# A change to a kernel

A Trainium2 kernel in raw Bass. Each change is traced through the code before it is run; then its result is given, and at the end why.

## The inputs

From the reference program:

~~~python
D_MODEL = 1024
BATCH = 1
SEQ = 512
DEPTH = 2
GRID_W = 64
CTX_LEN = 256
NORM_EPS = 1e-6
NA_HEADS = 8
NA_HEAD_DIM = 64
NA_WIDTH = NA_HEADS * NA_HEAD_DIM
NA_MAX_ROWS = 8
NA_COLS = 16
HY_WIDTH = D_MODEL - NA_WIDTH
HY_ORDER = 2
HY_SHORT = 3
HY_EMB = 33
HY_BANDS = (HY_EMB - 1) // 2
HY_FFN = 64
HY_MIN_DECAY = math.log(1e-2) / 1.5
HY_MAX_DECAY = math.log(1e-2) / 0.3
EVEN_IN = 3 * NA_WIDTH + (HY_ORDER + 1) * HY_WIDTH
RW_HEAD = 64
RW_HEADS = D_MODEL // RW_HEAD
RW_DECAY_LORA = 64
RW_AAA_LORA = 64
RW_GATE_LORA = 160
RW_GN_EPS = 64e-5
FFN_HIDDEN = -(-8 * D_MODEL // (3 * 256)) * 256
N_EVEN = (DEPTH + 1) // 2
N_ODD = DEPTH // 2
kernel_name = 'hybrid_natten_hyena_rwkv7_dit'
~~~

The reference program's inputs, by name, type and shape:

~~~text
x: float32 [1, 512, 1024]
c: float32 [1, 1024]
ctx: float32 [1, 256, 1024]
c_ctx: float32 [1024]
mod_w: float32 [2, 1024, 6144]
mod_b: float32 [2, 6144]
norm_g: float32 [2, 4, 1024]
ffn_w1: float32 [2, 1024, 2816]
ffn_w3: float32 [2, 1024, 2816]
ffn_w2: float32 [2, 2816, 1024]
mix_w_in: float32 [1, 1024, 3072]
mix_w_out: float32 [1, 1024, 1024]
na_rpb: float32 [1, 8, 15, 31]
hy_short_w: float32 [1, 3, 1536]
hy_short_b: float32 [1, 1536]
hy_pos_w1: float32 [1, 33, 64]
hy_pos_b1: float32 [1, 64]
hy_pos_w2: float32 [1, 64, 64]
hy_pos_b2: float32 [1, 64]
hy_pos_w3: float32 [1, 64, 2048]
hy_sin_freq: float32 [1, 64]
hy_skip: float32 [1, 2, 512]
rw_mu: float32 [1, 6, 1024]
rw_w_rkv: float32 [1, 3, 1024, 1024]
rw_w_o: float32 [1, 1024, 1024]
rw_w0: float32 [1, 2, 1024]
rw_w1: float32 [1, 2, 1024, 64]
rw_w2: float32 [1, 2, 64, 1024]
rw_a0: float32 [1, 2, 1024]
rw_a1: float32 [1, 2, 1024, 64]
rw_a2: float32 [1, 2, 64, 1024]
rw_g1: float32 [1, 1024, 160]
rw_g2: float32 [1, 160, 1024]
rw_k_k: float32 [1, 1024]
rw_k_a: float32 [1, 1024]
rw_r_k: float32 [1, 2, 16, 64]
rw_ln_w: float32 [1, 1024]
rw_ln_b: float32 [1, 1024]
~~~

## The kernel

This version passes the check below. Parts that the changes do not touch are left out, as marked.

~~~python
import concourse.bass as bass
from concourse import mybir
from contextlib import ExitStack
import numpy as np
import math
F32 = mybir.dt.float32
F32R = mybir.dt.float32r
ALU = mybir.AluOpType
ACT = mybir.ActivationFunctionType
AX_X = mybir.AxisListType.X
D = 1024
L = 512
C = 256
T = L + C
CT = D // 128
F = 2816
FT = F // 128
HALF = T // 2
# ... lines 19 to 27 left out
CH = 64
# ... lines 29 to 36 left out
def shape_constants():
    f4 = np.float32
# ... lines 39 to 51 left out
    for n in (L, C):
# ... lines 53 to 55 left out
        halves = np.concatenate([np.arange(0, n, 2), np.arange(1, n, 2)])
# ... lines 57 to 61 left out
    t["deltas"] = np.tile(np.abs(np.linspace(lo, hi, HW, dtype=f4))[None], (128, 1))
    s, q = np.arange(64)[:, None], np.arange(64)[None, :]
# ... lines 64 to 69 stand in the diff
    t["run"] = run
    t["ident2"] = np.tile(np.eye(64, dtype=f4), (2, 1))
    return t
def hybrid_dit_kernel(nc, a, out):
    ctx = ExitStack()
    with ctx:
        def sb(name, shape, dt=F32):
            return ctx.enter_context(nc.sbuf_tensor(name, shape, dt))
        def sem(name):
            return ctx.enter_context(nc.semaphore(name))
        PS = ctx.enter_context(nc.psum_tensor("PS", [128, 8, 512], F32))
        NROWS = (80, 96, 104, 80)
        PBASE = (0, 80, 176, 280)
# ... lines 83 to 86 left out
        with ExitStack() as places:
            ARENA = [places.enter_context(nc.sbuf_tensor(name, [128, n], F32)) for name, n in (
# ... lines 89 to 104 left out
        PC = sb("PC", [128, sum(NROWS)])
        modT = sb("modT", [128, 2, 48, 2])
        DER = sb("DER", [128, 2, 4, 2, 8])
        small = sb("small", [128, 64])
# ... lines 109 to 111 left out
        def carve(base, sizes):
            views, at = [], 0
            for n in sizes:
                views.append(base[:, at:at + n])
                at += n
            assert at <= base.shape[1], (at, base.shape)
            return views
# ... lines 119 to 123 left out
        SW_COL, SB_COL, SKIP_COL, MU_COL = (PBASE[2] + x for x in (0, 36, 48, 56))
        W0_COL, A0_COL, KK_COL, KA_COL, RK_COL, LNW_COL, LNB_COL = (PBASE[3] + x for x in (0, 16, 32, 40, 48, 64, 72))
        def halves(bank, n=T):
            if n == T:
                return PS[:, bank:bank + 2, 0:HALF]
            return PS[:, bank, 0:n]
        def as_halves(ap, n=T):
            return ap.rearrange("p (h t) -> p h t", h=2) if n == T else ap
# ... lines 132 to 173 left out
        def dense_load(sp, d, first=False):
# ... lines 175 to 222 left out
        def split_first_pe(pe, d, before, tiles_before, slots=2):
# ... lines 224 to 382 left out
        def norm_pe(pe, q, n, before, tiles=range(CT)):
# ... lines 384 to 563 left out
        def queries(tile, u):
            return tile[..., 128 * (u % 6):128 * (u % 6) + 128]
# ... lines 566 to 791 left out
        KR, ARG = carve(hyc[:, 240:1264], [HALF, HALF])
# ... lines 793 to 811 left out
            def done(self, ins, at):
                self.made += 1
                assert self[at] == self.made, at
                ins.then_inc(self.sem, 1)
# ... lines 816 to 1025 left out
            def turned(r, k, bank):
                act.wait_ge(HPE.sem, HPE[f"zt{r}.{k}"])
                HAC.done(nc.scalar.activation(ZTS[r % 2][:, k, :], PS[:, bank, 0:HW], ACT.Copy), f"zt{r}.{k}")
# ... lines 1029 to 1630 left out
        TC = 64
        NCH = T // TC
        NLAT = L // TC
        NX = NCH
        BK = 16
        NBLK = NX * 2 * (TC // BK)
        DEC0 = math.exp(-0.5)
        KDIR, RDIR, V0, V1, KK, KS, SG0, SU0, AA0, KT0, SG1, SU1, AA1, KT1, KM, ENDS, IDENT2, HONES = carve(
# ... lines 1639 to 1646 stand in the diff
        VD, SG, SU, AA, KT, KIN = (V0, V1), (SG0, SG1), (SU0, SU1), (AA0, AA1), (KT0, KT1), (KIN0, KIN1)
        ENDS = ENDS.rearrange("p (b e x) -> p b e x", b=2, e=2)
        RT = RT.rearrange("p (b e t) -> p b e t", b=2, e=2)
# ... lines 1650 to 1655 stand in the diff
        CD = CD.rearrange("p (e h w j t) -> p e h w j t", e=2, h=2, w=2, j=4)
        VTT = VTT.rearrange("p (j c) -> p j c", j=6)
        TOKB, TOKK = (x.rearrange("p (e j c) -> p e j c", e=2, j=6) for x in (TOKB, TOKK))
        XY = XY.rearrange("p (a h j t) -> p a h j t", a=5, h=2, j=6)
        MT, NE = (x.rearrange("p (e w j t) -> p e w j t", e=2, w=2, j=6) for x in (MT, NE))
        RSTEP = RSTEP.rearrange("p (w e j t) -> p w e j t", w=2, e=2, j=4)
        MK = MK.rearrange("p (e a t) -> p e a t", e=2, a=2)
        LV = LV.rearrange("p (e t) -> p e t", e=2)
        BLK, YB, PROD, XB = (x[0:NBLK, :] for x in (BLK, YB, PROD, XB))
# ... lines 1665 to 1671 stand in the diff
        x_back = sem("x_back")
        scan_in = sem("scan_in")
# ... lines 1674 to 1676 left out
        v_in = sem("v_in")
# ... lines 1678 to 1688 stand in the diff
        act_done = sem("act_done")
        pool_done = sem("pool_done")
# ... lines 1691 to 1693 left out
        class Marks(dict):
# ... lines 1695 to 1702 left out
            def done(self, ins, name, n):
                self.made += 1
                assert self[name, n] == self.made, (name, n)
# ... lines 1706 to 1732 stand in the diff
        FRONT_FREE = {"l00": (AC, "t00"), "l01": (AC, "t01"), "l10": (AC, "t10"), "l11": (AC, "t11"),
                      "A_0": (DV, "mA_0"), "A_1": (DV, "mA_1"), "cg": (AC, "gt"), "KD_0": (DV, "mD_0"),
# ... lines 1735 to 1739 left out
        def front_bank(name, n):
            return 4 + 2 * (FRONT_TURN[name, n] % 2)
# ... lines 1742 to 1747 left out
        def here(n):
            return 0 <= n < CT
        def projections_sp(sp, scan):
# ... lines 1751 to 1763 left out
            for t in range(len(PROJECTIONS) - 6, len(PROJECTIONS)):
# ... lines 1765 to 1770 stand in the diff
            g2, g2s = (a["rw_g2"][0, r0:r1, :].rearrange("r (c d) -> c r d", d=128) for r0, r1 in ((0, 128), (128, GLORA)))
# ... lines 1772 to 1788 left out
            sp.dma_start(HONES, a["headones"]).then_inc(hones_in, 16)
# ... lines 1790 to 1795 stand in the diff
            sp.dma_start(RUN, a["run"]).then_inc(scan_in, 16)
            sp.dma_start(MK, a["grammask"]).then_inc(scan_in, 16)
# ... lines 1798 to 1801 left out
            for i, n, c in ROUNDS:
                if here(c) and c:
                    sp.wait_ge(pe_done, PEM["l11", n])
                    lora_of(c)
# ... lines 1806 to 1820 stand in the diff
                        sp.wait_ge(kept_out[slot], 16 * CT)
                    sp.wait_ge(slots_used, 4 * value.base + 3 * CT)
                if here(c) and c:
                    sp.wait_ge(dve_done, DV["accr", n])
                    keys_of(c)
                    queries_of(c)
                    sp.wait_ge(pe_done, PEM["tV", n])
# ... lines 1828 to 1830 left out
                if here(n):
                    if here(i):
                        sp.wait_ge(pe_done, PEM["cg", i])
                    sp.dma_start(G2S, g2[n]).then_inc(gate2_in, 16)
                    sp.dma_start(G2S2[0:GR, :], g2s[n]).then_inc(gate2_in, 16)
                    for k, src, mark in ((2, YB, "sub"), (0, XB, "turn")):
                        sp.wait_ge(pool_done, PO[mark, n])
                        sp.dma_start(inv_dram[k:k + 2].rearrange("e x p b s t -> (x p b) e (s t)"),
                                     src.rearrange("q (e n) -> q e n", e=2)).then_inc(inv16_out, 16)
                        if mark == "sub":
                            sp.dma_start(turned_dram.rearrange("e j p b s t -> (j p b) e (s t)"),
# ... lines 1842 to 1862 stand in the diff
                s = t % SLOTS
# ... lines 1864 to 1870 left out
        def scan_pool(pool):
            sub = Chain(pool, sub_step)
# ... lines 1873 to 1889 stand in the diff
                    at = BK * s + s + 1
                    coef = strided(BLK[:, at:at + 1], (back - at, 2), (0, rows), (1, cols))
# ... lines 1892 to 1902 left out
                pool.wait_ge(pool_done, PO["sub", n])
                PO.done(nc.gpsimd.tensor_copy(XB.rearrange("q (e s t) -> q e s t", e=2, s=BK),
                                              YB.rearrange("q (e s t) -> q e t s", e=2, s=BK)), "turn", n)
                for e in range(2):
# ... lines 1907 to 1914 stand in the diff
                if k >= 2:
                    was, m = FRONT_ORDER[k - 2]
                    by, mark = FRONT_FREE.get(was, (AC, was))
                    pe.wait_ge(by.sem, by[mark, m])
                    if was == "cg":
                        pe.wait_ge(dve_done, DV["bonus", m])
                else:
                    pe.wait_ge(kept_tile, 2 * CT)
                return front_bank(name, n)
# ... lines 1924 to 1947 left out
            def tokens(n, name, src):
                b = front(name, n)
                for k in range(6):
                    last = nc.tensor.transpose(PS[:, b + k // 3, 128 * (k % 3):128 * (k % 3) + 128],
                                               src[:, 128 * k:128 * k + 128], ident[:, :])
# ... lines 1953 to 1959 stand in the diff
                pe.wait_ge(pool_done, PO["off_1", i])
# ... lines 1961 to 1973 left out
            def sweep(i, k, e):
# ... lines 1975 to 1981 stand in the diff
                else:
                    pe.wait_ge(dve_done, DV[f"u{k - 1}_{e}", i])
                u = {1: XY[:, 2 + e], 2: UO[:, e], 3: UE[:, e]}[k]
                for j in range(6):
                    for h, p in HQ:
                        kr, orow = (H2[p], H2[p ^ h]) if k % 2 else (H2[p ^ h], H2[p])
# ... lines 1988 to 1991 left out
            def turned(n, e):
                name = f"kT_{e}"
                b = front(name, n)
                for j in range(6):
                    for h, q in HQ:
                        t = slice(128 * j + 64 * q, 128 * j + 64 * q + 64)
                        last = nc.tensor.matmul(PS[H2[q ^ h], b + h, 64 * j:64 * j + 64], KIN[e][H2[h], t], IDENT2[H2[h], :],
                                                start=True, stop=True)
                PEM.done(last, name, n)
# ... lines 2001 to 2013 left out
            def gram_keys(n, e):
                name = f"KD_{e}"
                b = front(name, n)
                for j in range(4):
                    for p, pr in enumerate(H2):
                        t = slice(128 * j + 64 * p, 128 * j + 64 * p + 64)
                        for h, hr in enumerate(H2):
                            last = nc.tensor.matmul(PS[pr, b + h, 128 * j:128 * j + 128], SU[e][hr, t],
                                                    beside(RT[hr, n % 2, e, t], KIN[e][hr, t]), start=True, stop=True)
                PEM.done(last, name, n)
# ... lines 2024 to 2034 left out
            def value_gram(n, e):
                name = f"BV_{e}"
                b = front(name, n)
                pe.wait_ge(dve_done, DV[f"mL_{e}", n])
                pe.wait_ge(act_done, AC["tV", n])
                for j in range(6):
                    for h, p in HQ:
                        last = nc.tensor.matmul(PS[H2[p ^ h], b + h, 64 * j:64 * j + 64], KM[H2[p], e, h, j, :],
                                                VTT[H2[p], j, H2[h]], start=True, stop=True)
                PEM.done(last, name, n)
# ... lines 2045 to 2099 left out
            def outputs_carried(i):
# ... lines 2101 to 2110 left out
            def turned_sums(bank, src, groups):
                for j in range(groups):
                    last = nc.tensor.matmul(PS[:, bank, 2 * j:2 * j + 2], src[:, 128 * j:128 * j + 128],
                                            HONES[:, 0:128:64], start=True, stop=True)
                return last
            def chain(i, n):
                for e in range(2):
                    now, was = order(e)[n], order(e)[n - 1]
                    if n > 1:
                        pe.wait_ge(dve_done, DV[f"st{e}_{n - 1}", i])
                    for hr in H2:
                        last = nc.tensor.matmul(PS[hr, e, 0:64], MT[hr, e, now % 2, now // 2, :],
                                                NE[hr, e, was % 2, was // 2, :], start=True, stop=True)
                    PEM.done(last, f"c{e}_{n}", i)
            for i, n, c in ROUNDS:
                if here(i):
                    coupling(i)
# ... lines 2128 to 2135 stand in the diff
                    pe.wait_ge(dve_done, DV["bt_0", n])
                    pe.wait_ge(act_done, AC["first_0", n])
                    gram(n, 0)
                if here(i):
                    sweep(i, 3, 1)
                    pe.wait_ge(dve_done, DV["u3_0", i])
                    pe.wait_ge(act_done, AC["bv_1", i])
                    solve(i, "oo_0", [(0, j) for j in range(4)])
                    pe.wait_ge(dve_done, DV["u3_1", i])
                    solve(i, "oo_1", [(1, j) for j in range(4)])
                if here(n):
                    pe.wait_ge(dve_done, DV["bt_1", n])
                    pe.wait_ge(act_done, AC["first_1", n])
                    gram(n, 1)
                    if n == 0:
# ... lines 2151 to 2161 stand in the diff
                    turned(n, 0)
                if here(i):
                    transition_rest(i)
                    states(i, 0)
                if here(i - 1):
                    b = front("vr", i - 1)
                    pe.wait_ge(act_done, AC["vwide", i - 1])
# ... lines 2169 to 2209 left out
                if here(n):
                    pe.wait_ge(dve_done, DV["kt_1", n])
# ... lines 2212 to 2225 stand in the diff
                    pe.wait_ge(act_done, AC["ksq", c])
                    PEM.done(turned_sums(b, KS, 6), "kk", c)
# ... lines 2228 to 2238 stand in the diff
                    for j in range(6):
                        last = nc.tensor.transpose(PS[:, b + j // 3, 128 * (j % 3):128 * (j % 3) + 128],
                                                   KS[:, 128 * j:128 * j + 128], ident[:, :])
# ... lines 2242 to 2247 stand in the diff
                if here(i):
                    pe.wait_ge(act_done, AC["ys", i])
                    PEM.done(nc.tensor.matmul(PS[:, 3, 0:L], HONES, YS, start=True, stop=True), "mean", i)
# ... lines 2251 to 2254 left out
        def scan_act(act):
            def tangent(n, e, k):
                act.wait_ge(pe_done, PEM[f"l{e}{k}", n])
                AC.done(nc.scalar.activation(as_halves((SG, AA)[k][e]), halves(front_bank(f"l{e}{k}", n)), ACT.Tanh,
                                             scale=0.5, bias=pcol((PW0, PA0)[k] + e, n)), f"t{e}{k}", n)
# ... lines 2260 to 2265 left out
            def ends(n, e):
                last = (TC - 1, 0)[e]
                act.wait_ge(act_done, AC[f"ep_{e}", n])
# ... lines 2269 to 2275 stand in the diff
                first = (0, TC - 1)[e]
                act.wait_ge(dve_done, DV["kmul", n])
                AC.done(nc.scalar.activation(chunked(KIN[e])[:, :, first:first + 1], chunked(KK)[:, :, first:first + 1],
                                             ACT.Copy), f"first_{e}", n)
            def coupled(i, name, dst):
                act.wait_ge(pe_done, PEM[name, i])
                b = back_bank(name)
                AC.done(nc.scalar.activation(dst, PS[:, b:b + 2, 0:HALF], ACT.Copy), name, i)
            def tokens(n, name, dst):
                act.wait_ge(pe_done, PEM[name, n])
                AC.done(nc.scalar.activation(dst.rearrange("p (g k) c -> p g k c", g=2),
                                             halves(front_bank(name, n)).rearrange("p g (k c) -> p g k c", k=3), ACT.Copy),
                        name, n)
            def turned(n, e):
                act.wait_ge(pe_done, PEM[f"kT_{e}", n])
                AC.done(nc.scalar.activation(KINT[:, e].rearrange("p h j t -> p h (j t)"), paired(front_bank(f"kT_{e}", n)),
                                             ACT.Copy), f"kT_{e}", n)
            def paired(b):
                return PS[:, b:b + 2, 0:HALF]
            def solved(i, name, dst, src):
# ... lines 2296 to 2304 stand in the diff
                if here(i):
                    coupled(i, "tx", TX.rearrange("p e j t -> p e (j t)"))
# ... lines 2307 to 2321 left out
                if here(i):
# ... lines 2323 to 2328 stand in the diff
                    ends(n, 1)
                    if n == 0:
                        yield
                if here(i):
# ... lines 2333 to 2335 left out
                    b = back_bank("oo_2")
# ... lines 2337 to 2351 stand in the diff
                if here(i):
                    act.wait_ge(pe_done, PEM["cg", i])
                    if i:
                        act.wait_ge(dve_done, DV["z", i - 1])
                    AC.done(nc.scalar.activation(GTS, PS[:, front_bank("cg", i) + 1, 0:L], ACT.Copy), "gt", i)
                if i == CT - 1:
                    act.wait_ge(pe_done, PEM["n_1", i])
                    for k in range(CT - 1):
                        nc.scalar.activation(ZH[:, k, :], Z[:, k, :], ACT.Copy).then_inc(input_hi, 1)
                if here(n):
                    turned(n, 1)
                    tokens(n, "tV", VTT)
                    tokens(n, "tB_0", TOKB[:, 0])
# ... lines 2365 to 2371 stand in the diff
                        act.wait_ge(dve_done, DV["ba_1", n])
                    AC.done(nc.scalar.activation(KK, KDIR, ACT.Copy, scale=pcol(PKK, c)), "kc", c)
                    act.wait_ge(act_done, AC["kc", c])
# ... lines 2375 to 2380 stand in the diff
                if here(c):
                    act.wait_ge(dve_done, DV["krec", c])
# ... lines 2383 to 2396 left out
                if here(i):
                    act.wait_ge(dve_done, DV["cen", i])
# ... lines 2399 to 2402 left out
        def scan_dve(v):
            v.wait_ge(gains_ready, NMOD)
# ... lines 2405 to 2410 stand in the diff
                v.wait_ge(dve_done, DV[name, n])
            def banked(b):
                return PS[:, b:b + 2, 0:HALF].rearrange("p h (j t) -> p h j t", t=TC)
            def sweep(i, k, e):
# ... lines 2415 to 2421 stand in the diff
                b = back_bank(name)
# ... lines 2423 to 2429 stand in the diff
            def keys(n, e):
                chunked = lambda x: x.rearrange("p (j t) -> p j t", t=TC)
                v.wait_ge(act_done, AC[f"ep_{e}", n])
                now, before = ((slice(1, TC), slice(0, TC - 1)), (slice(0, TC - 1), slice(1, TC)))[e]
                DV.done(nc.vector.tensor_tensor(chunked(KIN[e])[:, :, now], chunked(KK)[:, :, now],
# ... lines 2435 to 2444 stand in the diff
                DV.done(nc.vector.tensor_tensor(RT[:, n % 2, e, :], RDIR, SG[e][:, 0:L], ALU.mult), f"rt_{e}", n)
            def direct(n, e):
                DV.done(nc.vector.tensor_tensor(KT[e], KT[e], KDIR, ALU.mult), f"kd_{e}", n)
            def decayed(n, e):
                after(f"kd_{e}", n)
                DV.done(nc.vector.tensor_tensor(SU[e], KT[e], SU[e], ALU.mult), f"kt_{e}", n)
# ... lines 2451 to 2483 left out
            def transition_rest(i):
                v.wait_ge(pe_done, PEM["mr_2", i])
                b = back_bank("mr_2")
                for e in range(2):
                    DV.done(nc.vector.tensor_tensor(MT[:, e, :, 4:6, :], banked(b)[:, :, 2 * e:2 * e + 2, :],
                                                    IDENT2.unsqueeze(1).unsqueeze(1).broadcast_to([128, 2, 2, TC]), ALU.add),
                            f"m5_{e}", i)
            def states(i, e):
                v.wait_ge(pe_done, PEM[f"n_{e}", i])
                ends = ENDS[:, i % 2, e, :].rearrange("p (j w) -> p w j", w=2).unsqueeze(3).broadcast_to([128, 2, 6, TC])
                DV.done(nc.vector.tensor_tensor(NE[:, e], banked(back_bank(f"n_{e}")), ends, ALU.mult), f"n_{e}", i)
            def steps(i, *which):
                for k in which:
                    for e in range(2):
                        now = order(e)[k]
                        v.wait_ge(pe_done, PEM[f"c{e}_{k}", i])
                        at = NE[:, e, now % 2, now // 2, :]
                        DV.done(nc.vector.scalar_tensor_tensor(at, PS[:, e, 0:64], ENDS[:, i % 2, e, now:now + 1], at,
                                                               ALU.mult, ALU.add), f"st{e}_{k}", i)
            for i, n, c in ROUNDS:
# ... lines 2504 to 2509 stand in the diff
                    sweep(i, 1, 0)
# ... lines 2511 to 2531 left out
                if here(i - 1):
                    v.wait_ge(act_done, AC["groot", i - 1])
                    DV.done(nc.vector.reciprocal(VROOT, VROOT), "rec", i - 1)
# ... lines 2535 to 2540 stand in the diff
                                                           ALU.mult, ALU.mult), "f1", i - 1)
                    after("f1", i - 1)
                    DV.done(nc.vector.scalar_tensor_tensor(YS, YS, pcol(PLB, i - 1), EB, ALU.add, ALU.add), "f2", i - 1)
                    after("f2", i - 1)
                    v.wait_ge(act_done, AC["gt", i - 1])
                    DV.done(nc.vector.tensor_tensor(Z[:, i - 1, :], YS, GTS, ALU.mult), "z", i - 1)
                if here(n):
# ... lines 2548 to 2577 stand in the diff
                    steps(i, 3, 4, 5, 6)
                if here(n):
# ... lines 2580 to 2593 stand in the diff
                    for k in range(CT - 1):
# ... lines 2595 to 2609 stand in the diff
        inproj.done = IN_TILES
# ... lines 2611 to 2778 left out
    at = np.where(inside, key[:, None] - col[:, :, None] + WIN - 1, 2 * WIN - 1)
# ... lines 2780 to 2815 left out
~~~

## The check

Each version is built for the chip and then run in the instruction-level simulator with its race detector on. The run must end, and the outputs must be finite and agree with the reference within bounds. A version can fail by a data race, a semaphore race, a deadlock, NaN or inf, wrong values, a read of memory that it has not written, or a refusal by the build. The simulator fills memory that was never written with NaN and refuses most reads of bytes that still belong to an earlier tile. The race detector takes semaphore waits and drains, with what follows from them, as order. Queue order serves between TensorE's matmuls and transposes, except in the row-tile case below; on another engine it does not order a compute instruction's write after an earlier compute instruction's read, whatever the distance. It also counts as data races, when nothing orders them, two engines on one PSUM bank and 32-partition quadrant, reads included; two matmuls from different row tiles of one tiling mode into one bank and quadrant; and two Pool instructions in which different Q7 cores both read or both write the same 16 partitions, the cores being counted from each operand's start partition. A wait on an engine's compute instruction covers its earlier compute instructions. Most reads of SBUF or PSUM bytes last written under another tensor's name are refused, padding included.

## Change 1, to the kernel above

~~~diff
--- before.py
+++ after.py
@@ -64,6 +64,7 @@
     gram = np.stack([s < q, s <= q, s > q, s >= q], 1).reshape(64, 2, 2, 64)
     t["grammask"] = np.tile(gram, (2, 1, 1, 1)).astype(f4)
     apart = np.stack([gram[:, 0, 0] & (s // 16 != q // 16), gram[:, 1, 0] & (s // 16 != q // 16)], 1)
+    t["rowblock"] = np.tile((s // 16 == np.arange(4)[None]).astype(f4), (2, 1))
     t["blockmask"] = np.tile(apart, (2, 1, 1)).astype(f4)
     run = np.ones((128, T), f4)
     run[:, ::64] = 0.0
@@ -1639,8 +1640,8 @@
             ARENA[0], [T, L, T, T, T, T, T, T, T, T, T, T, T, T, 2 * T, 48, 64, 128])
         RT, KIN0, KIN1, ACC, AM, CD, VTT, TOKB = carve(ARENA[2], [4 * L, T, T, 2 * L, 4 * T, 2 * 2 * L, T, 2 * T])
         TOKK, KINT, BVT, XY, OOS, NE = carve(ARENA[3], [2 * T, 2 * T, 2 * T, 5 * T, 5 * T, 2 * T])
-        KROOT, VROOT, KA1, W2S, A2S, BLK, YB, PROD, XB, LV, RSTEP, G2S, G2S2, MT, UO = carve(
-            ARENA[5], [2 * NCH // 2, L // TC, CT, 128, 128, 512, 512, 512, 512, 2 * TC, 2 * L, 128, 128, 2 * T, 2 * T])
+        KROOT, VROOT, KA1, ROWB, W2S, A2S, BLK, YB, PROD, XB, LV, RSTEP, G2S, G2S2, MT, UO = carve(
+            ARENA[5], [2 * NCH // 2, L // TC, CT, 4, 128, 128, 512, 512, 512, 512, 2 * TC, 2 * L, 128, 128, 2 * T, 2 * T])
         MK, RUN, YS, FIN = carve(EXTRA, [4 * TC, T, L, L])
         EB, GTS = carve(hyc, [L, L])
         Z = Yf[:, 0:CT * L].rearrange("p (c t) -> p c t", c=CT)
@@ -1650,6 +1651,7 @@
         ACC = ACC.rearrange("p (b t) -> p b t", b=2)
         AM = AM.rearrange("p (b e h j t) -> p b e h j t", b=2, e=2, h=2, j=6)
         OO, TL, TX, UE = OOS[:, 0:4 * T], OOS[:, 0:2 * T], OOS[:, 2 * T:3 * T], OOS[:, 3 * T:5 * T]
+        XC, YC = (UE[:, k * 2 * NX * BK:(k + 1) * 2 * NX * BK].rearrange("p (x t) -> p x t", t=BK) for k in range(2))
         OO = OO.rearrange("p (e h j o t) -> p e h j o t", e=2, h=2, j=6, o=2)
         KM, KINT, BVT, TL, UE, UO = (x.rearrange("p (e h j t) -> p e h j t", e=2, h=2, j=6) for x in (KM, KINT, BVT, TL, UE, UO))
         TX = TX.rearrange("p (e j t) -> p e j t", e=2, j=6)
@@ -1665,7 +1667,8 @@
         PW0, PA0, PKK, PKA, PRK, PLW, PLB = 0, 2, 4, 5, 6, 8, 9
         x_keep = nc.dram_tensor("x_keep", (128, CT, L), F32, kind="Internal").ap()
         vkr_dram = nc.dram_tensor("vkr_dram", (3, CT, 128, T), F32, kind="Internal").ap()
-        blk_dram = nc.dram_tensor("blk_dram", (2, NX, 2, 4, BK, BK), F32, kind="Internal").ap()
+        GAP = TC * TC + TC
+        gram_dram = nc.dram_tensor("gram_dram", (2, NX, 2, GAP), F32, kind="Internal").ap()
         inv_dram = nc.dram_tensor("inv_dram", (4, NX, 2, 4, BK, BK), F32, kind="Internal").ap()
         turned_dram = nc.dram_tensor("turned_dram", (2, NX // 2, 2, 4, BK, BK), F32, kind="Internal").ap()
         x_kept = sem("x_kept")
@@ -1678,11 +1681,12 @@
         lora2_in = sem("lora2_in")
         gate2_in = sem("gate2_in")
         cols_halved = sem("cols_halved")
-        blk_out = sem("blk_out")
+        blk_out = sem("blk_out_0"), sem("blk_out_1")
         blk_back = sem("blk_back")
         inv16_out = sem("inv16_out")
         x0_in = sem("x0_in")
         y0_in = sem("y0_in")
+        yt_in = sem("yt_in")
         sub_step = sem("sub_step")
         pe_done = sem("pe_done")
         dve_done = sem("dve_done")
@@ -1706,27 +1710,27 @@
                 ins.then_inc(self.sem, 1)
         CHAIN = range(1, NCH - 1)
         PEM = Marks(pe_done, (
-            (0, "ta tx tb u1_0 BV_0 u1_1 u2_0 BV_1 u2_1 u3_0"), (1, "A_0"), (0, "u3_1 oo_0 oo_1"), (1, "A_1"), (0, "oo_2"),
-            (-1, "var"), (0, "mr_0 mr_1"), (1, "kT_0"), (0, "mr_2 n_0"), (-1, "vr"), (0, "cg"), (1, "kT_1"), (0, "n_1 yt"),
+            (0, "ta tx tb u1_0 BV_0 u1_1 BV_1 u2_0"), (-1, "var"), (0, "u2_1 u3_0"), (1, "A_0"), (0, "u3_1 oo_0 oo_1"),
+            (1, "A_1"), (0, "oo_2 mr_0 mr_1"), (1, "kT_0"), (0, "mr_2 n_0"), (-1, "vr"), (0, "cg"), (1, "kT_1"), (0, "n_1 yt"),
             (0, "c0_1 c1_1"), (1, "tV"), (0, "c0_2 c1_2"), (1, "tB_0"), (0, "c0_3 c1_3"), (1, "tB_1"), (0, "c0_4 c1_4"),
-            (1, "tK_0"), (0, "c0_5 c1_5"), (1, "KD_0"), (0, "c0_6 c1_6"), (1, "tK_1"), (0, "c0_7 c1_7"), (1, "CK_0"),
-            (0, "c0_8 c1_8"), (1, "KD_1"), (0, "c0_9 c1_9"), (2, "kk"), (0, "c0_10 c1_10"), (1, "CK_1"), (0, "ys"),
-            (2, "kr l00 l10"), (0, "mean"), (2, "l01 l11")))
+            (1, "tK_0"), (0, "c0_5 c1_5"), (1, "KD_0"), (0, "c0_6 c1_6"), (1, "tK_1"), (0, "c0_7 c1_7"), (2, "kk"),
+            (0, "c0_8 c1_8"), (1, "CK_0"), (0, "c0_9 c1_9"), (1, "KD_1"), (0, "c0_10 c1_10"), (2, "kr"), (1, "CK_1"),
+            (0, "ys"), (2, "l00 l10"), (0, "mean"), (2, "l01 l11")))
         DV = Marks(dve_done, (
-            (1, "scan_0 scan_1 kin_0"), (0, "u1_0"), (1, "ba_0"), (0, "u1_1 u2_0"), (1, "bt_0"), (0, "u2_1"), (1, "kin_1"),
-            (0, "u3_0"), (1, "ba_1"), (0, "u3_1"), (1, "bt_1 mA_0 mA_1"), (-1, "rec"),
-            (0, "m_0 r_0 m_1 r_1"), (-1, "f1 f2 z"), (1, "rt_0 kd_0"), (0, "m5_0 m5_1"), (1, "kt_0 rt_1"), (0, "n_0 bonus"),
-            (1, "kd_1 kt_1"), (0, "n_1 st0_1 st1_1"), (1, "acc_1"), (0, "st0_2 st1_2"), (1, "accr"),
+            (1, "scan_0 scan_1"), (0, "yx"), (1, "kin_0"), (0, "u1_0"), (1, "ba_0"), (0, "u1_1 u2_0"), (1, "bt_0"), (0, "u2_1"),
+            (1, "kin_1"), (0, "u3_0"), (1, "ba_1"), (0, "u3_1"), (1, "bt_1 mA_0 mA_1"), (-1, "rec"),
+            (0, "m_0 r_0 m_1 r_1 m5_0 m5_1 n_0"), (-1, "f1 f2 z"), (1, "rt_0 kd_0"), (0, "bonus"), (1, "kt_0"), (0, "n_1"),
+            (1, "rt_1 kd_1"), (0, "st0_1 st1_1"), (1, "kt_1"), (0, "st0_2 st1_2"), (1, "acc_1 accr"),
             (0, "st0_3 st1_3 st0_4 st1_4 st0_5 st1_5 st0_6 st1_6"), (1, "mK_0 mD_0"), (0, "st0_7 st1_7 st0_8 st1_8"),
-            (1, "mC_0 mL_0"), (0, "st0_9 st1_9"), (1, "mK_1 mD_1"), (0, "st0_10 st1_10"), (1, "mC_1 mL_1"),
-            (2, "kmax krec kmul"), (0, "cen")))
+            (2, "kmax krec"), (0, "st0_9 st1_9"), (1, "mC_0 mL_0"), (0, "st0_10 st1_10"), (1, "mK_1 mD_1"),
+            (2, "kmul"), (1, "mC_1 mL_1"), (0, "cen")))
         AC = Marks(act_done, (
-            (0, "ta"), (1, "ep_0"), (0, "tx"), (1, "en_0"), (0, "tb"), (1, "first_0 rate_0"), (0, "bv_0"),
-            (1, "ep_1 en_1 rate_1"), (0, "bv_1"), (1, "first_1 ends_0 ends_1"),
-            (0, "oo_0 oo_1 oo_2"), (-1, "groot"), (1, "kT_0"), (-1, "vwide"), (1, "acc_0"), (0, "gt"),
-            (1, "kT_1 tV tB_0 tB_1 tK_0 tK_1"), (2, "kc ksq"),
+            (0, "xx ta"), (1, "ep_0"), (0, "tx"), (1, "en_0"), (0, "tb"), (1, "first_0 rate_0"), (0, "bv_0"),
+            (1, "ep_1 en_1 rate_1"), (0, "bv_1"), (-1, "groot"), (1, "first_1 ends_0 ends_1"),
+            (0, "oo_0 oo_1 oo_2"), (-1, "vwide"), (1, "kT_0 acc_0"), (0, "gt"),
+            (1, "kT_1 tV tB_0 tB_1 tK_0"), (2, "kc ksq"), (1, "tK_1"),
             (2, "kroot kwide"), (0, "ys"), (2, "t00 t10"), (0, "sq"), (2, "t01 t11")))
-        PO = Marks(pool_done, ((1, "s00 s10 s01 s11 sub turn off_0 off_1"),))
+        PO = Marks(pool_done, ((1, "s00 s10 sub turn off_0 off_1"),))
         FRONT = ("l00 l10 l01 l11 A_0 A_1 cg kT_0 kT_1 tV tB_0 tB_1 tK_0 KD_0 tK_1 CK_0 KD_1 CK_1 kk BV_0 BV_1 kr var vr").split()
         FRONT_TURN = {at: k for k, at in enumerate([at for at in PEM if at[0] in FRONT])}
         FRONT_ORDER = list(FRONT_TURN)
@@ -1765,6 +1769,8 @@
                 keep(t)
                 if t in (18, 20):
                     next(scan)
+        H2 = [slice(0, 64), slice(64, 128)]
+        HQ = [(h, q) for q in range(2) for h in range(2)]
         PB = [(p, b) for p in range(2) for b in range(TC // BK)]
         def scan_sp(sp):
             w2, a2 = (a[name][0].rearrange("e r (c d) -> c (e r) d", d=128) for name in ("rw_w2", "rw_a2"))
@@ -1790,6 +1796,7 @@
             lora_of(0)
             sp.dma_start(IDENT2, a["ident2"]).then_inc(scan_in, 16)
             sp.dma_start(LV, a["blockmask"]).then_inc(scan_in, 16)
+            sp.dma_start(ROWB, a["rowblock"]).then_inc(scan_in, 16)
             yield
             sp.wait_ge(kept_out[0], 16 * 6)
             sp.wait_ge(kept_out[1], 16 * 5)
@@ -1806,15 +1813,14 @@
                 if here(n):
                     for e in range(2):
                         sp.wait_ge(dve_done, DV[f"mA_{e}", n])
-                        blocks = AM[:, n % 2, e].rearrange("p h j t -> p (h j) t")
                         for p in range(2):
-                            for b in range(4):
-                                at = 64 * p + BK * b
-                                sp.dma_start(blk_dram[e, :, p, b].rearrange("x s t -> s x t"),
-                                             blocks[at:at + BK, :, BK * b:BK * b + BK]).then_inc(blk_out, 16)
-                    sp.wait_ge(blk_out, 256 * n + 256)
-                    sp.dma_start(BLK.rearrange("q (e n) -> q e n", e=2),
-                                 blk_dram.rearrange("e x p b s t -> (x p b) e (s t)")).then_inc(blk_back, 16)
+                            sp.dma_start(gram_dram[e, :, p, 0:TC * TC].rearrange("x (s t) -> s x t", t=TC),
+                                         AM[H2[p], n % 2, e].rearrange("p h j t -> p (h j) t")).then_inc(blk_out[e], 16)
+                    for e in range(2):
+                        sp.wait_ge(blk_out[e], 32 * n + 32)
+                        diagonal = bass.AP(gram_dram.tensor, gram_dram[e].offset, [[BK * TC + BK, NBLK], [TC, BK], [1, BK]])
+                        sp.dma_start(BLK[:, BK * BK * e:BK * BK * (e + 1)].rearrange("q (s t) -> q s t", t=BK),
+                                     diagonal).then_inc(blk_back, 16)
                 if n == 0:
                     yield
                     for slot in range(3):
@@ -1842,21 +1848,15 @@
                                          src[NBLK // 2:NBLK, :].rearrange("q (e n) -> q e n", e=2)).then_inc(inv16_out, 16)
                     sp.wait_ge(inv16_out, 48 * n + 48)
                     if here(i):
-                        sp.wait_ge(pe_done, PEM["tb", i])
-                    for p, b in PB:
-                        sp.dma_start(XY[64 * p + BK * b:64 * p + BK * b + BK, 0:2, :, :, BK * b:BK * b + BK]
-                                     .rearrange("s a h j t -> s (a h j) t"),
-                                     inv_dram[0:2, :, p, b].rearrange("a x s t -> s (a x) t")).then_inc(x0_in, 16)
+                        sp.wait_ge(pe_done, PEM["yt", i])
+                    for k, dst, landed in ((0, XC, x0_in), (2, YC, y0_in)):
+                        sp.dma_start(dst, inv_dram[k:k + 2].rearrange("a x p b s t -> (p b s) (a x) t")).then_inc(landed, 16)
                     if here(i):
                         sp.wait_ge(dve_done, DV["u3_1", i])
                     for p, b in PB:
-                        sp.dma_start(XY[64 * p + BK * b:64 * p + BK * b + BK, 2:4, :, :, BK * b:BK * b + BK]
-                                     .rearrange("s a h j t -> s (a h j) t"),
-                                     inv_dram[2:4, :, p, b].rearrange("a x s t -> s (a x) t")).then_inc(y0_in, 16)
-                    for p, b in PB:
                         at = 64 * (1 - p) + BK * b
                         sp.dma_start(XY[at:at + BK, 4, :, :, BK * b:BK * b + BK].rearrange("s e j t -> s (e j) t"),
-                                     turned_dram[:, :, p, b].rearrange("e j s t -> s (e j) t")).then_inc(y0_in, 16)
+                                     turned_dram[:, :, p, b].rearrange("e j s t -> s (e j) t")).then_inc(yt_in, 16)
             sp.wait_ge(pe_done, PEM["ys", CT - 1])
         def projections_pool(pool, scan):
             for t in range(len(PROJECTIONS)):
@@ -1873,17 +1873,17 @@
             for _, n, _ in ROUNDS:
                 if not here(n):
                     continue
-                for k, xs in enumerate((SG, AA)):
-                    for e, x in enumerate(xs):
-                        pool.wait_ge(act_done, AC[f"t{e}{k}", n])
-                        PO.done(nc.gpsimd.tensor_scalar(x, x, 0.5, 0.5, ALU.mult, ALU.add), f"s{e}{k}", n)
-                    if n == 0:
-                        yield
+                for e, x in enumerate(SG):
+                    pool.wait_ge(act_done, AC[f"t{e}0", n])
+                    PO.done(nc.gpsimd.tensor_scalar(x, x, 0.5, 0.5, ALU.mult, ALU.add), f"s{e}0", n)
+                if n == 0:
+                    yield
+                    yield
                 if n:
                     pool.wait_ge(inv16_out, 48 * n)
                 sub.link(nc.gpsimd.memset(YB, 0.0))
                 sub.link(nc.gpsimd.memset(strided(YB, (256, 2), (BK + 1, BK)), 1.0))
-                pool.wait_ge(blk_back, 16 * n + 16)
+                pool.wait_ge(blk_back, 32 * n + 32)
                 for s in range(BK - 1):
                     m, back = BK - 1 - s, 256 + BK * (BK - 1 - s)
                     rows, cols = s + 1, BK - 1 - s
@@ -1907,8 +1907,6 @@
                     PO.done(nc.gpsimd.tensor_tensor(AM[:, n % 2, e], AM[:, n % 2, e],
                                                     LV[:, e:e + 1, :].unsqueeze(1).broadcast_to([128, 2, 6, TC]), ALU.mult),
                             f"off_{e}", n)
-        H2 = [slice(0, 64), slice(64, 128)]
-        HQ = [(h, q) for q in range(2) for h in range(2)]
         def scan_pe(pe):
             def front(name, n):
                 k = FRONT_TURN[name, n]
@@ -1953,7 +1951,7 @@
                 PEM.done(last, name, n)
             def coupling(i):
                 b = back("ta", i)
-                pe.wait_ge(x0_in, 128 * i + 128)
+                pe.wait_ge(act_done, AC["xx", i])
                 pe.wait_ge(pool_done, PO["off_0", i])
                 coupled(i, b, 0, "ta")
                 b = back("tx", i)
@@ -1975,7 +1973,7 @@
                 name = f"u{k}_{e}"
                 b = back(name, i)
                 if k == 1:
-                    pe.wait_ge(y0_in, 256 * i + 256)
+                    pe.wait_ge(dve_done, DV["yx", i])
                     pe.wait_ge(act_done, AC["tx", i])
                     if e:
                         pe.wait_ge(act_done, AC["tb", i])
@@ -2128,8 +2126,13 @@
                     sweep(i, 1, 0)
                     value_gram(i, 0)
                     sweep(i, 1, 1)
+                    value_gram(i, 1)
                     sweep(i, 2, 0)
-                    value_gram(i, 1)
+                if here(i - 1):
+                    b = front("var", i - 1)
+                    pe.wait_ge(act_done, AC["sq", i - 1])
+                    PEM.done(turned_sums(b, FIN, 4), "var", i - 1)
+                if here(i):
                     sweep(i, 2, 1)
                     sweep(i, 3, 0)
                 if here(n):
@@ -2151,11 +2154,6 @@
                         yield
                 if here(i):
                     solve(i, "oo_2", [(e, j) for e in range(2) for j in (4, 5)])
-                if here(i - 1):
-                    b = front("var", i - 1)
-                    pe.wait_ge(act_done, AC["sq", i - 1])
-                    PEM.done(turned_sums(b, FIN, 4), "var", i - 1)
-                if here(i):
                     transition(i, 0)
                     transition(i, 1)
                 if here(n):
@@ -2212,14 +2210,6 @@
                     tokens(n, "tK_1", SU[1])
                 if here(i):
                     chain(i, 7)
-                if here(n):
-                    gram_rest(n, 0)
-                if here(i):
-                    chain(i, 8)
-                if here(n):
-                    gram_keys(n, 1)
-                if here(i):
-                    chain(i, 9)
                 if here(c):
                     b = front("kk", c)
                     pe.wait_ge(hones_in, 16)
@@ -2228,11 +2218,15 @@
                     if c == 0:
                         yield
                 if here(i):
+                    chain(i, 8)
+                if here(n):
+                    gram_rest(n, 0)
+                if here(i):
+                    chain(i, 9)
+                if here(n):
+                    gram_keys(n, 1)
+                if here(i):
                     chain(i, 10)
-                if here(n):
-                    gram_rest(n, 1)
-                if here(i):
-                    outputs_carried(i)
                 if here(c):
                     b = front("kr", c)
                     pe.wait_ge(act_done, AC["kwide", c])
@@ -2242,6 +2236,11 @@
                     PEM.done(last, "kr", c)
                     if c == 0:
                         yield
+                if here(n):
+                    gram_rest(n, 1)
+                if here(i):
+                    outputs_carried(i)
+                if here(c):
                     lora(c, 0)
                     if c == 0:
                         yield
@@ -2269,7 +2268,7 @@
                 AC.done(nc.scalar.activation(ENDS[:, n % 2, e, :].unsqueeze(2), chunked(SG[e])[:, :, last:last + 1], ACT.Copy),
                         f"ends_{e}", n)
             def rate(n, e):
-                act.wait_ge(pool_done, PO[f"s{e}1", n])
+                act.wait_ge(act_done, AC[f"t{e}1", n])
                 AC.done(nc.scalar.activation(KT[e], AA[e], ACT.Identity, scale=pcol(PKA, n), bias=KA1[:, n:n + 1]),
                         f"rate_{e}", n)
             def first_keys(n, e):
@@ -2296,9 +2295,14 @@
                 act.wait_ge(pe_done, PEM[name, i])
                 AC.done(nc.scalar.activation(dst, src, ACT.Copy, scale=-1.0), name, i)
             flat = OO.rearrange("p e h j o t -> p e h (j o t)")
-            act.wait_ge(cols_halved, 2)
+            act.wait_ge(cols_halved, 3)
             for i, n, c in ROUNDS:
                 if here(i):
+                    act.wait_ge(x0_in, 16 * i + 16)
+                    for b in range(4):
+                        last = nc.scalar.activation(XY[:, 0:2, :, :, BK * b:BK * b + BK].rearrange("p a h j t -> p (a h j) t"),
+                                                    XC, ACT.Copy, scale=ROWB[:, b:b + 1])
+                    AC.done(last, "xx", i)
                     coupled(i, "ta", TL[:, 0].rearrange("p h j t -> p h (j t)"))
                 if here(n):
                     rising(n, 0)
@@ -2323,6 +2327,10 @@
                     act.wait_ge(pe_done, PEM["BV_1", i])
                     AC.done(nc.scalar.activation(BVT[:, 1].rearrange("p h j t -> p h (j t)"),
                                                  paired(front_bank("BV_1", i)), ACT.Copy), "bv_1", i)
+                if here(i - 1):
+                    act.wait_ge(pe_done, PEM["var", i - 1])
+                    AC.done(nc.scalar.activation(VROOT, PS[:, front_bank("var", i - 1), 0:8], ACT.Sqrt, scale=1.0 / CH,
+                                                 bias=small[:, 3:4]), "groot", i - 1)
                 if here(n):
                     first_keys(n, 1)
                     ends(n, 0)
@@ -2337,15 +2345,11 @@
                     solved(i, "oo_2", flat[:, :, :, 512:768],
                            PS[:, b:b + 2, :].rearrange("p h (e x) -> p e h x", e=2))
                 if here(i - 1):
-                    act.wait_ge(pe_done, PEM["var", i - 1])
-                    AC.done(nc.scalar.activation(VROOT, PS[:, front_bank("var", i - 1), 0:8], ACT.Sqrt, scale=1.0 / CH,
-                                                 bias=small[:, 3:4]), "groot", i - 1)
-                if here(n):
-                    turned(n, 0)
-                if here(i - 1):
                     act.wait_ge(dve_done, DV["rec", i - 1])
                     AC.done(nc.scalar.activation(FIN.rearrange("p (k t) -> p k t", t=TC),
                                                  VROOT.unsqueeze(2).broadcast_to([128, 8, TC]), ACT.Copy), "vwide", i - 1)
+                if here(n):
+                    turned(n, 0)
                 if here(n):
                     act.wait_ge(dve_done, DV["kd_0", n])
                     AC.done(nc.scalar.activation(ACC[:, n % 2, :], KT[0][:, 0:L], ACT.Copy, scale=pcol(PRK, n)), "acc_0", n)
@@ -2365,7 +2369,6 @@
                     tokens(n, "tB_1", TOKB[:, 1])
                 if here(n):
                     tokens(n, "tK_0", TOKK[:, 0])
-                    tokens(n, "tK_1", TOKK[:, 1])
                 if here(c):
                     act.wait_ge(keys_in, 16 * c + 16)
                     if c:
@@ -2375,6 +2378,8 @@
                     AC.done(nc.scalar.activation(KS, KK, ACT.Square), "ksq", c)
                     if c == 0:
                         yield
+                if here(n):
+                    tokens(n, "tK_1", TOKK[:, 1])
                 if here(c):
                     act.wait_ge(pe_done, PEM["kk", c])
                     AC.done(nc.scalar.activation(KROOT, PS[:, front_bank("kk", c), 0:12], ACT.Sqrt), "kroot", c)
@@ -2405,6 +2410,9 @@
             nc.vector.tensor_scalar(PC[:, W0_COL:W0_COL + 32], PC[:, W0_COL:W0_COL + 32], 0.5, None, ALU.mult)\
               .then_inc(cols_halved, 1)
             v.wait_ge(input_split, SPLIT_MIX + 3 * CT)
+            nc.vector.tensor_scalar(PC[:, KA_COL:KA_COL + CT], PC[:, KA_COL:KA_COL + CT], 0.5, None, ALU.mult)\
+              .then_inc(cols_halved, 1)
+            v.wait_ge(cols_halved, 2)
             nc.vector.tensor_scalar(KA1, PC[:, KA_COL:KA_COL + CT], -1.0, 1.0, ALU.mult, ALU.add).then_inc(cols_halved, 1)
             v.wait_ge(x_kept, 16)
             def after(name, n):
@@ -2415,7 +2423,7 @@
                 name = f"u{k}_{e}"
                 v.wait_ge(pe_done, PEM[name, i])
                 if k == 1:
-                    v.wait_ge(y0_in, 256 * i + 256)
+                    v.wait_ge(yt_in, 128 * i + 128)
                 first = XY[:, 2 + e, 0, 0, 0:1]
                 other = XY[:, 4, e, 0, 0:1] if k % 2 else XY[:, 2 + e, 1, 0, 0:1]
                 dst = (UE if k == 2 else UO)[:, e].rearrange("p h j t -> p h (j t)")
@@ -2423,7 +2431,7 @@
                 DV.done(nc.vector.tensor_tensor(dst, strided(first, (other.offset - first.offset, 2), (1, HALF)),
                                                 PS[:, b:b + 2, 0:HALF], ALU.subtract), name, i)
             def sums(n, e):
-                v.wait_ge(scan_in, 16 * 4)
+                v.wait_ge(scan_in, 16 * 5)
                 v.wait_ge(pool_done, PO[f"s{e}0", n])
                 flip = (lambda x: x) if e == 0 else (lambda x: x[:, ::-1])
                 DV.done(nc.vector.tensor_tensor_scan(flip(SU[e]), RUN, flip(SG[e]), 0.0, ALU.mult, ALU.add), f"scan_{e}", n)
@@ -2435,10 +2443,10 @@
                                                 chunked(SG[e])[:, :, before], ALU.mult), f"kin_{e}", n)
             def based(n, e):
                 v.wait_ge(act_done, AC[f"rate_{e}", n])
-                DV.done(nc.vector.tensor_tensor(AA[e], KK, AA[e], ALU.mult), f"ba_{e}", n)
+                DV.done(nc.vector.scalar_tensor_tensor(AA[e], AA[e], 1.0, KK, ALU.add, ALU.mult), f"ba_{e}", n)
             def removed(n, e):
                 after(f"ba_{e}", n)
-                DV.done(nc.vector.tensor_tensor(AA[e], AA[e], SU[e], ALU.mult), f"bt_{e}", n)
+                DV.done(nc.vector.scalar_tensor_tensor(AA[e], AA[e], 0.5, SU[e], ALU.mult, ALU.mult), f"bt_{e}", n)
             def queries(n, e):
                 v.wait_ge(slots_used, 4 * value.base + 3 * CT)
                 v.wait_ge(queries_in, 16 * n + 16)
@@ -2504,6 +2512,13 @@
                 if here(n):
                     sums(n, 0)
                     sums(n, 1)
+                if here(i):
+                    v.wait_ge(y0_in, 16 * i + 16)
+                    for b in range(4):
+                        last = nc.vector.tensor_scalar(XY[:, 2:4, :, :, BK * b:BK * b + BK].rearrange("p a h j t -> p (a h j) t"),
+                                                       YC, ROWB[:, b:b + 1], None, ALU.mult)
+                    DV.done(last, "yx", i)
+                if here(n):
                     after("kmul", n)
                     keys(n, 0)
                 if here(i):
@@ -2535,6 +2550,8 @@
                 if here(i):
                     transition(i, 0)
                     transition(i, 1)
+                    transition_rest(i)
+                    states(i, 0)
                 if here(i - 1):
                     v.wait_ge(pe_done, PEM["vr", i - 1])
                     DV.done(nc.vector.scalar_tensor_tensor(YS, YS, pcol(PLW, i - 1), PS[:, front_bank("vr", i - 1), 0:L],
@@ -2548,30 +2565,28 @@
                     queries(n, 0)
                     direct(n, 0)
                 if here(i):
-                    transition_rest(i)
-                if here(n):
-                    decayed(n, 0)
-                    queries(n, 1)
-                if here(i):
-                    states(i, 0)
                     v.wait_ge(pe_done, PEM["cg", i])
                     DV.done(nc.vector.tensor_tensor(EB, PS[:, front_bank("cg", i), 0:L], VD[i % 2][:, 0:L], ALU.mult),
                             "bonus", i)
                 if here(n):
+                    decayed(n, 0)
+                if here(i):
+                    states(i, 1)
+                if here(n):
+                    queries(n, 1)
                     direct(n, 1)
-                    decayed(n, 1)
-                if here(i):
-                    states(i, 1)
+                if here(i):
                     after("n_1", i)
                     steps(i, 1)
+                if here(n):
+                    decayed(n, 1)
+                if here(i):
+                    steps(i, 2)
                 if here(n):
                     v.wait_ge(act_done, AC["acc_0", n])
                     acc = ACC[:, n % 2, :]
                     DV.done(nc.vector.scalar_tensor_tensor(acc, KT[1][:, 0:L], pcol(PRK + 1, n), acc, ALU.mult, ALU.add),
                             "acc_1", n)
-                if here(i):
-                    steps(i, 2)
-                if here(n):
                     after("acc_1", n)
                     DV.done(nc.vector.tensor_tensor(acc, acc, RDIR, ALU.mult), "accr", n)
                 if here(i):
@@ -2580,14 +2595,23 @@
                     mask_keys(n, 0)
                 if here(i):
                     steps(i, 7, 8)
+                if here(c):
+                    v.wait_ge(act_done, AC["kroot", c])
+                    DV.done(nc.vector.tensor_scalar(KROOT, KROOT, 1e-12, None, ALU.max), "kmax", c)
+                    after("kmax", c)
+                    DV.done(nc.vector.reciprocal(KROOT, KROOT), "krec", c)
+                if here(i):
+                    steps(i, 9)
                 if here(n):
                     mask_rest(n, 0)
                 if here(i):
-                    steps(i, 9)
+                    steps(i, 10)
                 if here(n):
                     mask_keys(n, 1)
-                if here(i):
-                    steps(i, 10)
+                if here(c):
+                    v.wait_ge(pe_done, PEM["kr", c])
+                    DV.done(nc.vector.tensor_tensor(as_halves(KK), as_halves(KK), halves(front_bank("kr", c)), ALU.mult),
+                            "kmul", c)
                 if here(n):
                     mask_rest(n, 1)
                 if i == CT - 1:
@@ -2595,15 +2619,6 @@
                         v.wait_ge(input_hi, SPLIT_MIXOUT + k + 1)
                         nc.vector.tensor_tensor(ZL[:, k, :], Z[:, k, :], ZH[:, k, :].bitcast(F32), ALU.subtract)\
                           .then_inc(input_split, 1)
-                if here(c):
-                    v.wait_ge(act_done, AC["kroot", c])
-                    DV.done(nc.vector.tensor_scalar(KROOT, KROOT, 1e-12, None, ALU.max), "kmax", c)
-                    after("kmax", c)
-                    DV.done(nc.vector.reciprocal(KROOT, KROOT), "krec", c)
-                if here(c):
-                    v.wait_ge(pe_done, PEM["kr", c])
-                    DV.done(nc.vector.tensor_tensor(as_halves(KK), as_halves(KK), halves(front_bank("kr", c)), ALU.mult),
-                            "kmul", c)
                 if here(i):
                     v.wait_ge(pe_done, PEM["mean", i])
                     DV.done(nc.vector.scalar_tensor_tensor(YS, PS[:, 3, 0:L], -1.0 / CH, YS, ALU.mult, ALU.add), "cen", i)
~~~

### Trace

1. Hunks in order.
- Constants: adds `t["rowblock"]`, shape (128, 4).
- ARENA[5] carve: adds ROWB, 4 columns.
- New views XC, YC over UE.
- `blk_dram` becomes `gram_dram`, GAP = 4160.
- `blk_out` becomes two semaphores; `yt_in` is new.
- PEM, DV, AC, PO reordered; new marks `yx`, `xx`; `s01`, `s11` removed.
- H2, HQ moved up.
- SP: ROWB load on `scan_in`; gram store and diagonal load; XC/YC loads on `x0_in`, `y0_in`; turned loads on `yt_in`.
- Pool: AA rescale removed; `blk_back` 32n+32.
- PE: waits on `xx`, `yx`; var, BV_1, kk, kr moved.
- ACT: `rate` waits on `t{e}1`; `cols_halved` 3; XY[0:2] expansion; groot, vwide, tK_1 moved.
- DVE: KA halved; `yt_in` wait; `scan_in` 80; XY[2:4] expansion; ba/bt rewritten; m5, n_0, kt, kmax, krec, kmul moved.

2. Do the new views fit? XC is 2·12·16 = 384 columns at OOS[2304:2688], YC at [2688:3072], both inside UE[:, e=0] (2304:3072). Source `(p b s) (a x) t` is 128 × 24 × 16, matching `p x t`. The DRAM strides merge: s 16, b 256, p 1024; x 2048, a 24576.

3. Is the diagonal pattern right? Step is 16·64+16 = 1040, and 4·1040 = 4160 = GAP, so block q = (x p b) lands at (x p)·4160 + b·1040. The last element inside a gram is 3120+15·64+15 = 4095, so the 64 unwritten pad words are never read. NBLK = 96 matches BLK's partitions.

4. DMA counts. `blk_out[e]` gains 32 per round, waited at 32n+32 before any later store. `blk_back` gains 32, Pool waits 32n+32: 32 at n=0, 256 at n=7. `x0_in` and `y0_in` gain 16, waited 16i+16; `yt_in` gains 128, waited 128i+128. `scan_in`: IDENT2, LV, ROWB, RUN, MK give 80, waited as the full count. `cols_halved`: W0 → 1, KA → 2, KA1 → 3. DVE waits for exactly 2 before issuing the third increment, ACT waits for 3. Every wait equals a running total.

5. Mark order against code. PE: ta tx tb u1_0 BV_0 u1_1 BV_1 u2_0, var, u2_1 u3_0; later c7, kk, c8, CK_0, c9, KD_1, c10, kr, CK_1, ys, l00. This matches the hunks. DV: m5, n_0 after r_1; f1 f2 z; rt_0 kd_0; bonus; kt_0; n_1; rt_1 kd_1; st1; kt_1; st2; acc_1 accr; kmax krec after st8; kmul after mD_1. AC: vwide before kT_0 acc_0; kc ksq before tK_1. The asserts in `done` hold for the printed parts.

6. Is UE free when XC/YC of tile n land, and free again before UE is written? SP waits `PEM["yt", i]`, which follows u3_0 (reads UE) and oo, mr; PE's later steps depend on AC oo, so OO writes precede. Whether `outputs_carried` or anything after yt reads OO is in omitted lines. On the other side, DVE's u2_0 writes UE[:, 0] after PE u2_0, which follows ta (waited `xx`) and u1_0 (waited `yx`). That chain covers both reads.

7. Are the XY expansions ordered after earlier readers? `xx` waits `x0_in`, behind SP's `yt` wait, so PE's reads of XY[0:2] in round i−1 are done. `yx` waits `y0_in`, behind PE yt, behind oo_1, which waits `DV["u3_1", i]`, the last DVE reader of XY[2:4]. DVE u1 reads XY[2+e] after PE u1, which waited `yx`. ROWB for DVE: `sums` waited `scan_in` 80 in the first round. For ACT: `x0_in` follows mA, which follows `sums`. Off-block rows now get zeros from finite XC.

8. Arithmetic. With t = tanh, old a = 0.5t+0.5, KT = ka·a + 1 − ka = 0.5ka·t + 1 − 0.5ka. New: scale = 0.5ka, KA1 = 1 − 0.5ka. Equal. ba·bt: (t+1)·KK·0.5·SU = a·KK·SU. Equal. `rate` still precedes `based` through `AC["rate"]`.

9. Removed Pool waits. `t01` of c overwriting AA after tB reads follows PE order through l01. `based` reaches t{e}1 through rate. SG keeps its Pool step. Yield count on Pool stays two.

10. Deadlock through moved front banks? var(i−1) is two turns after BV_0 and needs `sq`, done in the prior round. A_0 waits on var's freeing, A_1 two after var... the order is BV_0, BV_1, var, A_0, A_1, kT_0, vr, cg. A_0 is freed by BV_1, A_1 by var (groot, after bv_1 on ACT, needing only PE var). vr needs vwide, needing rec, which DVE issues after mA_1; vwide sits after oo_2 on ACT. cg waits kT_0, after vwide. DVE now runs m5 and n_0 before f1: PE mr_2 comes after kT_0, whose front waits A_0 → mA_0, earlier on DVE. n_0 precedes vr on PE. No cycle here.

11. Later fronts: tK_0, KD_0, tK_1, kk, CK_0, KD_1, kr, CK_1. kk waits KD_0 → mD_0 and ksq; ksq needs `keys_in` for c, behind SP's `DV["accr", n]`, before st3. CK_0 waits AC tK_1, after ksq. KD_1 waits kroot. DVE kmax after st8 needs kroot ← kk, before c8. kr needs kwide ← krec. kmul follows mD_1, and KD_1 precedes kr. mC_1 needs CK_1, freed by KD_1's mask. The waits are satisfiable.

12. KS and KK reuse. ksq(c) writes KS after kr(n) read it: kc waits `ba_1` of n, behind kmul(n), behind kr. kwide overwrites KS after kk via kroot. kc writes KK after kin and ba reads, covered by ba_1; `first_1` on ACT read KK earlier, covered through `keys_in` ← accr, behind mA_1, behind A_1, which waited first_1.

13. Moved DVE neighbours. `direct(n, 1)` now is followed by st1 then kt_1 with `after("kd_1")`. acc_1 reads KT[1] written by kd_1; `decayed` waited on kd_1 earlier on that queue, so it is covered. `states(i, 0)` writes NE[:,0] earlier, behind PE n_0. FIN: vwide writes after var read, through groot → rec. VROOT: groot(i−1) now comes earlier, overwriting after vwide(i−2) read on ACT; var waits `AC["sq", i-1]`, later than vwide(i−2), which orders it. sq(i) writes FIN after vr via cen, as the chain mean ← ys.

14. gram_dram reuse. Round n+1 stores overwrite data read by the round n diagonal load; SP waited on `PO["sub", n]`, behind `blk_back`. BLK overwrite follows the same wait. AM reads by the stores precede Pool's `off` write through blk_out → blk_back. DVE's mA overwrite of the same n%2 slot comes two rounds on.

15. KA halving is written after `input_split` and read by ACT after `cols_halved` 3. Keys DMA into KDIR after `accr`: kd_1 and rt_1 precede it. BV_1 moved earlier reads KM, VTT with its own waits; BVT readers are in omitted lines. `a["rowblock"]` is supplied by code left out.

16. Weighing. No printed line yields a certain fault. The riskiest new access is the XC/YC landing in UE, aliased with OO's upper part, closed by `sp.wait_ge(pe_done, PEM["yt", i])` and by the `xx`/`yx` waits on PE. Residual risk is a race in omitted readers of OO after yt. The forecast is a pass.

Verdict before the run: it passes the check (chance of passing: 66 in 100).

### Result

The version passed the check. It also gave the right result on a Trainium2 chip.

## Why change 1 passed

A near version failed with a semaphore race:

~~~text
SemaphoreRace: SP (I-478) waits for semaphore $199 blk_out >= 32, which can be met by SP (I-472) (incremented it to 16), SP (I-473) (incremented it to 32) and also by SP (I-475) (incremented it to 48), SP (I-476) (incremented it to 64): on hardware the wait may pass after either.
~~~

From that version to this one:

~~~diff
--- before.py
+++ after.py
@@ -1682,5 +1682,5 @@
         gate2_in = sem("gate2_in")
         cols_halved = sem("cols_halved")
-        blk_out = sem("blk_out")
+        blk_out = sem("blk_out_0"), sem("blk_out_1")
         blk_back = sem("blk_back")
         inv16_out = sem("inv16_out")
@@ -1816,7 +1816,7 @@
                         for p in range(2):
                             sp.dma_start(gram_dram[e, :, p, 0:TC * TC].rearrange("x (s t) -> s x t", t=TC),
-                                         AM[H2[p], n % 2, e].rearrange("p h j t -> p (h j) t")).then_inc(blk_out, 16)
+                                         AM[H2[p], n % 2, e].rearrange("p h j t -> p (h j) t")).then_inc(blk_out[e], 16)
                     for e in range(2):
-                        sp.wait_ge(blk_out, 64 * n + 32 * (e + 1))
+                        sp.wait_ge(blk_out[e], 32 * n + 32)
                         diagonal = bass.AP(gram_dram.tensor, gram_dram[e].offset, [[BK * TC + BK, NBLK], [TC, BK], [1, BK]])
                         sp.dma_start(BLK[:, BK * BK * e:BK * BK * (e + 1)].rearrange("q (s t) -> q s t", t=BK),
~~~

The most fragile place is the new round trip of the gram through `gram_dram`. SP issues four stores per round, two for each `e`, before it waits for any of them, and each diagonal load needs only the two stores of its own `e`.

The Trainium skill, "DMA: Bandwidth & Descriptors", states the deciding rule: when DMAs in flight share one semaphore, a partial count can be filled by a later DMA, and completion is not FIFO per issuing engine.

The near version had one `blk_out` and waited `64 * n + 32 * (e + 1)`, which is 32 at n = 0, e = 0, with 64 in flight. The message says this: I-478 waits for 32, which I-472 and I-473 or I-475 and I-476 can meet. These are likely the e = 0 and e = 1 stores. The load could then read `gram_dram[0]` before it landed (not run on a chip). Message and page agree.

This version has `sem("blk_out_0"), sem("blk_out_1")` and `sp.wait_ge(blk_out[e], 32 * n + 32)`, the full count of that semaphore: 32 at n = 0, 256 at n = 7. The kernel before the change was safe with one semaphore because `256 * n + 256` counted all 16 stores.

The trace in hindsight. Step 4 decided it: `blk_out[e]` "gains 32 per round, waited at 32n+32", the full count.

Step 10 is false at "A_0 waits on var's freeing": a front waits on the one two before it, so in the order BV_0, BV_1, var, A_0, A_1 it is A_0 that waits on BV_1 and A_1 that waits on var. The step itself corrects this in what follows, so its conclusion stands.

Steps 6 and 15 rested on left-out lines: readers of OO after `yt`, BVT readers, the supply of `a["rowblock"]`. Step 10 assumed the front mark that frees var. Step 12 assumed `kwide` writes KS after `kroot`. The simulator pass settles these for the check; the chip run gave the right result.

To carry over. When a change splits one DMA wait into per-part waits, check that each wait equals the total of all increments issued on that semaphore so far, leaving out only increments ordered after the wait or after the increments it counts; a wait on part of the DMAs in flight together needs a semaphore of its own for that part.
